# Forward pass of a recurrent-convolution-attention network block followed by two layers

A Trainium2 kernel in raw Bass, and a series of changes to it. Each change is traced through the code, then its result is given.

A first section runs once and a layer section runs twice in `Fori` loops, and the blocks of the scalar, vector and tensor engines walk the same sequence of stages. Weight units pass through a ring of three slots: the sync engine loads `raw`, the scalar engine writes the rounded part `hi`, the vector engine writes the remainder `lo`, and the tensor engine multiplies with both parts into the PSUM tensors `acc` and `work`. Each `norm` squares rows on the scalar engine, takes inverse roots on gpsimd, scales on the vector engine and transposes on the tensor engine, leaving `xT_hi` and `xT_lo` as operands. Attention is a list of jobs, two in flight, whose buffers alternate by `n % 2`. Counting semaphores order the engines, with most thresholds computed by `Section.at` from the section, the layer and the index of the step.

## The inputs

The reference program's inputs, by name, type and shape:

~~~text
x: float32 [1, 256, 1024]
mem: float32 [1, 256, 1024]
ffn1_norm: float32 [1, 1024]
ffn1_w_in: float32 [1, 1024, 5632]
ffn1_w_out: float32 [1, 2816, 1024]
mix_norm: float32 [1, 1024]
mem_norm: float32 [1, 1024]
w_in: float32 [1, 1024, 2048]
lru_conv_w: float32 [1, 4, 512]
lru_conv_b: float32 [1, 512]
lru_a_w: float32 [1, 8, 64, 64]
lru_a_b: float32 [1, 8, 64]
lru_x_w: float32 [1, 8, 64, 64]
lru_x_b: float32 [1, 8, 64]
lru_lambda: float32 [1, 512]
moba_q_norm: float32 [1, 64]
moba_k_norm: float32 [1, 64]
mem_w_kv: float32 [1, 1024, 512]
mem_q_norm: float32 [1, 64]
mem_k_norm: float32 [1, 64]
w_out: float32 [1, 1024, 1024]
ffn2_norm: float32 [1, 1024]
ffn2_w_in: float32 [1, 1024, 5632]
ffn2_w_out: float32 [1, 2816, 1024]
mem_2: float32 [1, 256, 1024]
positions_2: int32 [1, 256]
ffn1_norm_pre_2: float32 [2, 1024]
ffn1_norm_post_2: float32 [2, 1024]
ffn1_w_in_2: float32 [2, 1024, 5632]
ffn1_w_out_2: float32 [2, 2816, 1024]
mix_norm_pre_2: float32 [2, 1024]
mix_norm_post_2: float32 [2, 1024]
mem_norm_2: float32 [2, 1024]
w_mix_in_2: float32 [2, 1024, 6424]
conv_w_2: float32 [2, 3, 512]
cmp_pos_k_2: float32 [2, 32, 64]
cmp_pos_v_2: float32 [2, 32, 64]
cmp_k_w1_2: float32 [2, 2048, 256]
cmp_k_b1_2: float32 [2, 256]
cmp_k_w2_2: float32 [2, 256, 64]
cmp_v_w1_2: float32 [2, 2048, 256]
cmp_v_b1_2: float32 [2, 256]
cmp_v_w2_2: float32 [2, 256, 64]
w_mem_kv_2: float32 [2, 1024, 1024]
w_branch_conv_2: float32 [2, 512, 1024]
w_branch_nsa_2: float32 [2, 512, 1024]
w_branch_mem_2: float32 [2, 512, 1024]
w_mix_out_2: float32 [2, 1024, 1024]
ffn2_norm_pre_2: float32 [2, 1024]
ffn2_norm_post_2: float32 [2, 1024]
ffn2_w_in_2: float32 [2, 1024, 5632]
ffn2_w_out_2: float32 [2, 2816, 1024]
~~~

## The kernel

This version passes the check below. Parts that the changes do not touch are left out, as marked.

~~~python
from contextlib import ExitStack
import numpy as np
import concourse.bass as bass
from concourse import mybir
F32 = mybir.dt.float32
F32R = mybir.dt.float32r
I32 = mybir.dt.int32
ALU = mybir.AluOpType
ACT = mybir.ActivationFunctionType
AX_X = mybir.AxisListType.X
P = 128
T = 256
TT = T // P
D = 1024
KD = D // P
D_FF = 2816
LAYERS = 2
EPS = 1e-6
NEG = -1e30
BIG = 3e38
HD = 64
MEM_HD = 128
LRU_TILES = 4
LRU_C = 8.0
CONV_W = 4
CONV2_W = 3
CMP_BLOCK, CMP_STRIDE = 32, 16
N_CMP = T // CMP_STRIDE - 1
CMP_PAIRS = CMP_BLOCK // 2
GROUPS = 2
NSA_HEADS = 8
GATES = 3 * NSA_HEADS
ROT = 8
ROPE_THETA = 500000.0
UNIT = 2048
RING = 3
CHUNK = 256
CHUNKS = D_FF // CHUNK
FFN_UNITS = 3 * CHUNKS
# ... lines 40 to 45 left out
L_CONV = L_FFN1 + FFN_UNITS
L_KV, L_Q, L_KVS, L_QMEM, L_MERGE = L_CONV + 6, L_CONV + 7, L_CONV + 9, L_CONV + 11, L_CONV + 13
L_CMPK = L_MERGE + 12
L_CMPV, L_BR = L_CMPK + 2, L_CMPK + 4
L_OUT = L_BR + 6
L_FFN2 = L_OUT + 4
L_UNITS = L_FFN2 + FFN_UNITS
assert B1_UNITS % RING == 0 and L_UNITS % RING == 0
UNITS = B1_UNITS + LAYERS * L_UNITS
# ... lines 55 to 59 left out
S_GATE, S_ROT, S_PLAIN, S_KC, S_VC, S_SMALL = 0, 1, 5, 7, 8, 9
# ... lines 61 to 72 left out
CONST = {}
CONST_N = columns(CONST, [("ident", P), ("causal", 384), ("zero", 1), ("cmp_mask", TT * 16),
                          ("cmp_valid", TT), ("inv_freq", ROT)])
ALIBI_N = 4 * 384
class Section:
    def __init__(self, layer=None):
        self.layer = layer
    def at(self, first, per_layer, k):
        return k if self.layer is None else self.layer * per_layer + (first + k)
    def unit(self, n):
        return self.at(B1_UNITS, L_UNITS, n)
    def landed(self, n):
        return self.at(16 * B1_UNITS // RING, 16 * L_UNITS // RING, 16 * (n // RING + 1))
    def small(self, f):
        return self.at(S1_SMALL, S_SMALL, f)
    def fill(self, f):
        return self.at(F1_FILLS, F_FILLS, f)
# ... lines 90 to 93 left out
    def __init__(self, eng, sem, first, per_layer):
        self.eng, self.sem, self.totals = eng, sem, (first, per_layer)
    def enter(self, sec):
        self.sec, self.n = sec, 0
# ... lines 98 to 101 left out
    def after(self, value):
        self.eng.wait_ge(self.sem, value)
    def link(self, ins):
        self.after(self.mark(ins))
# ... lines 106 to 108 left out
class Job:
    def __init__(self, q, k, v, bias, scale, keys, causal, m, row, tile, first, last, factor=None):
        self.q, self.k, self.v, self.bias, self.scale = q, k, v, bias, scale
        self.keys, self.causal, self.m, self.row = keys, causal, m, row
        self.tile, self.first, self.last, self.factor = tile, first, last, factor
        self.key_tiles = -(-keys // P)
        self.tile_done = last and (m == P or row > 0)
    def width(self, i):
        return min(self.keys, P * (i + 1)) if self.causal else self.keys
    def rows(self, kt):
        return min(P, self.keys - P * kt)
    def span(self, kt):
        return P * kt if self.causal else 0
    def blocks(self):
        return [(kt, i, T * kt + P * i - self.span(kt))
                for kt in range(self.key_tiles) for i in range(TT) if P * i >= self.span(kt)]
    def pt_width(self):
        return T * self.key_tiles - sum(self.span(kt) for kt in range(self.key_tiles))
def build(nc, stream, x_in, mem1_in, mem2_in, pos_in, const_in, alibi_in, out):
    with ExitStack() as ctx:
# ... lines 129 to 134 left out
        def place(name, shape, start, dtype=F32):
            return nc.alloc_sbuf_tensor_at(name, shape, dtype, offset=start).ap()
        def new(name, shape, dtype=F32):
            return place(name, shape, room(4 * int(np.prod(shape[1:]))), dtype)
        raw = new("raw", [P, RING, UNIT])
        hi = new("hi", [P, RING, UNIT], F32R)
        lo = new("lo", [P, RING, UNIT], F32R)
        x = new("x", [P, TT, D])
        r_scaled = room(8192)
        xs = place("xs", [P, TT, D], r_scaled)
        heads1 = place("heads1", [P, TT, 16, HD], r_scaled)
        rot = place("rot", [P, TT, 16, HD], r_scaled)
        xT_hi = new("xT_hi", [P, KD, T], F32R)
        xT_lo = new("xT_lo", [P, KD, T], F32R)
        params = new("params", [P, 2 * UNIT])
        r_memk = room(4096)
        memkT = place("memkT", [P, 4, T], r_memk)
        lru_y = place("lru_y", [P, LRU_TILES, T], r_memk)
        memv = new("memv", [P, TT, 512])
        r_big = room(24576)
        mem_in = place("mem_in", [P, TT, D], r_big)
        lru_in = place("lru_in", [P, LRU_TILES, T + CONV_W - 1], r_big)
        lru_xb = place("lru_xb", [P, LRU_TILES, T], r_big + 4160)
        lru_r = place("lru_r", [P, LRU_TILES, T], r_big + 4160 + 4096)
        lru_i = place("lru_i", [P, LRU_TILES, T], r_big + 4160 + 2 * 4096)
        lru_a = place("lru_a", [P, LRU_TILES, T], r_big + 4160 + 3 * 4096)
        conv_in = place("conv_in", [P, 3 * 4 * T], r_big)
        conv_v = place("conv_v", [P, 4, T + CONV2_W - 1], r_big + 12288)
        conv_y = place("conv_y", [P, 4, T], r_big + 12288 + 4160)
        merge = place("merge", [P, 3 * KD * T], r_big)
        merged_hi = place("merged_hi", [P, KD, T], r_big, F32R)
        merged_lo = place("merged_lo", [P, KD, T], r_big + 8192, F32R)
        r_mix = room(24576)
        mix_hi = place("mix_hi", [P, KD, T], r_mix, F32R)
        mix_lo = place("mix_lo", [P, KD, T], r_mix + 8192, F32R)
        alibi = place("alibi", [P, 4, 384], r_mix + 16384)
# ... lines 171 to 181 left out
        qT = place("qT", [P, 4, T], r_qT)
        lru_g = place("lru_g", [P, LRU_TILES, T], r_qT)
        hT_hi = place("hT_hi", [P, 2, T], r_qT, F32R)
        hT_lo = place("hT_lo", [P, 2, T], r_qT + 2048, F32R)
# ... lines 186 to 188 left out
        merged = place("merged", [P, KD, T], r_headT)
        qmemT = new("qmemT", [P, 4, T])
        v_sb = new("v_sb", [P, TT, 2, P])
        r_prob = room(4096)
        prob = place("prob", [P, 2, TT, T], r_prob)
        lru_m = place("lru_m", [P, LRU_TILES, T], r_prob)
        silu_a = place("silu_a", [P, TT, CHUNK], r_prob)
        h_sb = place("h_sb", [P, TT, CHUNK], r_prob + 2048)
# ... lines 197 to 200 left out
        q_sb = place("q_sb", [P, TT, 512], r_pT)
        const = new("const", [P, CONST_N])
        gw_hi = place("gw_hi", [P, KD, GATES], r_pT, F32R)
        gw_lo = place("gw_lo", [P, KD, GATES], r_pT + 4 * KD * GATES, F32R)
        hid = [new(f"hid{c}", [P, 2, GROUPS * N_CMP]) for c in range(2)]
        kcT = new("kcT", [P, GROUPS * N_CMP])
        vc = new("vc", [P, GROUPS, HD])
        gates = new("gates", [P, TT, GATES])
        pos_i = new("pos_i", [P, TT], I32)
        angle = new("angle", [P, 6, TT * ROT])
        trig = new("trig", [P, 2, TT, ROT])
        sums = new("sums", [P, 32])
        var = new("var", [P, 32])
        rstd = new("rstd", [P, 32])
        ysums = new("ysums", [P, TT, 2])
        neg_half = new("neg_half", [P, 32])
        soft = new("soft", [P, 2, 3, TT])
        lam_t = new("lam_t", [P, 7, LRU_TILES])
        def cst(name):
            at, n = CONST[name]
            return const[:, at:at + n]
        def b1p(name):
            at, n = B1P[name]
            return params[:, at:at + n]
        def lp(name):
            at, n = LP[name]
            return params[:, at:at + n]
        ident = cst("ident")
        causal = cst("causal")
        cmp_mask = cst("cmp_mask").rearrange("p (i n) -> p i n", i=TT)
        def psum(name):
            return ctx.enter_context(nc.psum_tensor(name, [P, 4, 512], F32))
        acc = psum("acc")
        work = psum("work")
        def sem(name):
            return ctx.enter_context(nc.semaphore(name))
        landed = [sem(f"landed{s}") for s in range(RING)]
        hi_ready, lo_ready, unit_used = sem("hi_ready"), sem("lo_ready"), sem("unit_used")
        const_in_sem, x_loaded, mem_loaded = sem("const_loaded"), sem("x_loaded"), sem("mem_loaded")
        half_set = sem("half_set")
        sq_ready, pow_asked, pow_ready = sem("sq_ready"), sem("pow_asked"), sem("pow_ready")
# ... lines 242 to 244 left out
        hT_ready, hThi_ready, hTlo_ready = sem("hT_ready"), sem("hThi_ready"), sem("hTlo_ready")
        ysq_ready, x_ready = sem("ysq_ready"), sem("x_ready")
        small_ready, evac_done = sem("small_ready"), sem("evac_done")
        qk_ready, scored, exp_ready, p_ready = sem("qk_ready"), sem("scored"), sem("exp_ready"), sem("p_ready")
# ... lines 249 to 267 left out
        POWS = (5, 7)
        JOBS = (8, 28)
        TILES = (4, 8)
        def jobs_of(sec):
            if sec.layer is None:
                def head(kind, h):
                    return headT[HD * (h % 2):HD * (h % 2) + HD, 2 * kind + h // 2, :]
                made = []
                for h in range(4):
                    made.append(Job(
                        q=lambda i, h=h: head(0, h)[:, P * i:P * i + P], k=lambda n, h=h: head(1, h)[:, 0:n],
                        v=lambda kt, h=h: v_sb[:, kt, h // 2, HD * (h % 2):HD * (h % 2) + HD],
                        bias=lambda i, n, h=h: alibi[:, h, P * i:P * i + n], scale=HD ** -0.5, keys=T,
                        causal=True, m=HD, row=HD * (h % 2), tile=h // 2, first=True, last=True))
                for h in range(4):
                    made.append(Job(
                        q=lambda i, h=h: head(2, h)[:, P * i:P * i + P], k=lambda n, h=h: head(3, h)[:, 0:n],
                        v=lambda kt, h=h: memv[:, kt, T + HD * h:T + HD * h + HD],
                        bias=lambda i, n: cst("zero").to_broadcast([P, n]), scale=HD ** -0.5, keys=T,
                        causal=False, m=HD, row=HD * (h % 2), tile=2 + h // 2, first=True, last=True))
                return made
            made = []
            for h in range(NSA_HEADS):
                g, pair, row = h // (NSA_HEADS // GROUPS), h // 2, HD * (h % 2)
                rows = slice(row, row + HD)
                common = dict(scale=HD ** -0.5, m=HD, row=row, tile=pair)
                made.append(Job(
                    q=lambda i, rows=rows, pair=pair: qT[rows, pair, P * i:P * i + P],
                    k=lambda n, rows=rows, g=g: kcT[rows, N_CMP * g:N_CMP * g + n],
                    v=lambda kt, g=g: vc[0:N_CMP, g, :], bias=lambda i, n: cmp_mask[:, i, 0:n], keys=N_CMP,
                    causal=False, first=True, last=False,
                    factor=lambda i, h=h: gates[:, i, 3 * h:3 * h + 1], **common))
                for s in range(2):
                    made.append(Job(
                        q=lambda i, rows=rows, pair=pair: headT[rows, pair, P * i:P * i + P],
                        k=lambda n, rows=rows, g=g, s=s: headT[rows, 4 + 2 * s + g, 0:n],
                        v=lambda kt, g=g, s=s: v_sb[:, kt, s, HD * g:HD * g + HD],
                        bias=lambda i, n: causal[:, P * i:P * i + n], keys=T, causal=True,
                        first=False, last=s == 1,
                        factor=lambda i, h=h, s=s: gates[:, i, 3 * h + 1 + s:3 * h + 2 + s], **common))
            for h in range(4):
                made.append(Job(
                    q=lambda i, h=h: qmemT[:, h, P * i:P * i + P], k=lambda n, h=h: memkT[:, h, 0:n],
                    v=lambda kt, h=h: memv[:, kt, MEM_HD * h:MEM_HD * h + MEM_HD],
                    bias=lambda i, n: cst("zero").to_broadcast([P, n]), scale=MEM_HD ** -0.5, keys=T, causal=False, m=MEM_HD,
                    row=0, tile=4 + h, first=True, last=True))
            return made
        def tile_bank(t):
            return (acc, work)[t % 2][:, 3, 0:T]
        def tile_dst(sec, t):
            if sec.layer is None:
                return mix_hi[:, 4 + t, :], mix_lo[:, 4 + t, :]
            return br_hi[1 + t // 4][:, t % 4, :], br_lo[1 + t // 4][:, t % 4, :]
        @block.sync
        def _(sp):
            for s in range(RING):
                sp.dma_start(raw[:, s, :], stream[s]).then_inc(landed[s], 16)
            with sp.Fori(1, UNITS // RING) as turn:
                for s in range(RING):
                    sp.wait_ge(lo_ready, turn * RING + (s - RING + 1))
                    sp.dma_start(raw[:, s, :], stream[turn * RING + s]).then_inc(landed[s], 16)
            sp.wait_ge(x_ready, 12 * (1 + LAYERS))
            sp.dma_start(out.rearrange("(i p) d -> p i d", p=P), x).then_inc(stored, 16)
            sp.wait_ge(stored, 16)
        @block.gpsimd
        def _(pool):
            nc.gpsimd.memset(neg_half, -0.5).then_inc(half_set, 1)
            pool.dma_start(mem_in, mem1_in.rearrange("(i p) d -> p i d", p=P)).then_inc(mem_loaded, 16)
            pool.wait_ge(half_set, 1)
            def inverse_roots(sec, widths):
                for k, n in enumerate(widths):
                    pool.wait_ge(pow_asked, sec.at(*POWS, k + 1))
                    nc.gpsimd.tensor_tensor(rstd[:, 0:n], var[:, 0:n], neg_half[:, 0:n], ALU.pow).then_inc(pow_ready, 1)
            inverse_roots(Section(), [TT, TT, TT, 32, TT])
            with pool.Fori(0, LAYERS) as layer:
                pool.wait_ge(x_ready, layer * 12 + 8)
                pool.dma_start(mem_in, mem2_in.rearrange("(i p) d -> p i d", p=P)).then_inc(mem_loaded, 16)
                inverse_roots(Section(layer), [TT] * 7)
        @block.scalar
        def _(act):
            def split_high(sec, n, trip=0):
                s = n % RING
                wait(act, unit_used, sec.unit(n - RING + 1) + trip * RING)
                act.wait_ge(landed[s], sec.landed(n) + trip * 16)
                nc.scalar.activation(hi[:, s, :], raw[:, s, :], ACT.Copy).then_inc(hi_ready, 1)
            def copy_params(sec, n):
                act.wait_ge(landed[n % RING], sec.landed(n))
                nc.scalar.activation(params[:, n * UNIT:n * UNIT + 1024], raw[:, n % RING, 0:1024], ACT.Copy).then_inc(hi_ready, 1)
            def norm(sec, k, src, gain):
                for i in range(TT):
                    if k > 0:
                        wait(act, x_ready, sec.at(12, 12, 4 * (k - 2) + 2 * i + 2 if k > 1 else 0))
                    nc.scalar.activation(xs[:, i, :], src[:, i, :], ACT.Square, accum_out=sums[:, i:i + 1]).then_inc(sq_ready, 1)
                for kt in range(KD):
                    act.wait_ge(xT_ready, sec.at(16, 16, 4 * k + kt // 2 + 1))
                    nc.scalar.activation(xT_hi[:, kt, :], acc[:, kt // 2, T * (kt % 2):T * (kt % 2) + T], ACT.Copy,
                                         scale=gain[:, kt:kt + 1]).then_inc(xhi_ready, 1)
            def ffn(sec, u0, k, more):
                c0 = sec.at(2 * CHUNKS, 2 * CHUNKS, k * CHUNKS)
                def silu(j, n, trip=0):
                    for i in range(TT):
                        if i == 0:
                            act.wait_ge(ab_ready, c0 + j + 1)
                        else:
                            act.wait_ge(unit_used, sec.unit(n + 1) + trip * RING)
                        nc.scalar.activation(silu_a[:, i, :], work[:, i, 0:CHUNK], ACT.Silu).then_inc(silu_ready, 1)
                def high_hT(j):
                    act.wait_ge(hT_ready, c0 + j + 1)
                    nc.scalar.activation(hT_hi.rearrange("p f t -> p (f t)"), work[:, 2, :], ACT.Copy).then_inc(hThi_ready, 1)
                split_high(sec, u0 + 2)
                split_high(sec, u0 + 3)
                silu(0, u0 + 1)
                with act.Fori(1, CHUNKS - 1) as j:
                    high_hT(j - 1)
                    split_high(sec, u0 + 1, j)
                    split_high(sec, u0 + 2, j)
                    silu(j, u0, j)
                    split_high(sec, u0 + 3, j)
                last = CHUNKS - 1
                high_hT(last - 1)
                split_high(sec, u0 + 3 * last + 1)
                split_high(sec, u0 + 3 * last + 2)
                silu(last, u0 + 3 * last)
                if more:
                    split_high(sec, u0 + FFN_UNITS)
                high_hT(last)
                if more:
                    split_high(sec, u0 + FFN_UNITS + 1)
            def post_sums(sec, n, r):
                act.wait_ge(unit_used, sec.unit(n + 1))
                for b in range(4):
                    i, c = b // 2, b % 2
                    nc.scalar.activation(xs[:, i, 512 * c:512 * c + 512], acc[:, b, :], ACT.Square,
                                         accum_out=ysums[:, i, c:c + 1]).then_inc(ysq_ready, 1)
            def by_unit(sec, f, n, trip=0):
# ... lines 403 to 409 left out
            def attention(sec):
                jobs = jobs_of(sec)
                def exps(n, job):
                    for i in range(TT):
                        act.wait_ge(scored, sec.at(2 * JOBS[0], 2 * JOBS[1], 2 * n + i + 1))
                        p = prob[:, n % 2, i, 0:job.width(i)]
                        nc.scalar.activation(p, p, ACT.Exp, bias=soft[:, n % 2, 0, i:i + 1], scale=-1.0,
                                             accum_out=soft[:, n % 2, 1, i:i + 1]).then_inc(exp_ready, 1)
                def copy_pT(n, job):
                    act.wait_ge(pT_ready, sec.at(*JOBS, n + 1))
                    r, w = job.rows(0), job.pt_width()
                    nc.scalar.activation(probT[0:r, n % 2, 0:w], acc[0:r, 2, 0:w], ACT.Copy).then_inc(pT_copied, 1)
                def high_tile(job):
                    act.wait_ge(tile_ready, sec.at(*TILES, job.tile + 1))
                    nc.scalar.activation(tile_dst(sec, job.tile)[0], tile_bank(job.tile),
                                         ACT.Copy).then_inc(tile_hi, 1)
                exps(0, jobs[0])
                for n, job in enumerate(jobs):
                    if n + 1 < len(jobs):
                        exps(n + 1, jobs[n + 1])
                    copy_pT(n, job)
                    if n and jobs[n - 1].tile_done:
                        high_tile(jobs[n - 1])
                high_tile(jobs[-1])
            act.dma_start(x, x_in.rearrange("(i p) d -> p i d", p=P)).then_inc(x_loaded, 16)
            act.dma_start(const, const_in).then_inc(const_in_sem, 16)
            act.dma_start(pos_i, pos_in).then_inc(const_in_sem, 16)
            act.dma_start(alibi.rearrange("p h n -> p (h n)"), alibi_in).then_inc(const_in_sem, 16)
            sec = Section()
            copy_params(sec, 0)
            act.wait_ge(lo_ready, 1)
            act.wait_ge(trig_asked, 1)
            nc.scalar.activation(trig.rearrange("p c i r -> p (c i r)"), angle[:, 4:6, :].rearrange("p c n -> p (c n)"),
                                 ACT.Sin).then_inc(trig_ready, 1)
            act.wait_ge(lam_asked, 1)
            nc.scalar.activation(lam_t[:, 1, :], lam_t[:, 0, :], ACT.Exp).then_inc(lam_exp, 1)
            act.wait_ge(mem_loaded, 16)
            split_high(sec, B1_MEM)
            split_high(sec, B1_MEM + 1)
            norm(sec, 0, mem_in, b1p("g_mem"))
            split_high(sec, B1_MEM + 2)
            split_high(sec, B1_MEM + 3)
# ... lines 452 to 488 left out
            act.wait_ge(evac_done, F1_GATE + 2)
            for ct in range(LRU_TILES):
                nc.scalar.activation(lru_a[:, ct, :], lru_r[:, ct, :], ACT.Exp, scale=lam_t[:, 5, ct:ct + 1])
                ins = nc.scalar.activation(lru_m[:, ct, :], lru_r[:, ct, :], ACT.Tanh, scale=lam_t[:, 6, ct:ct + 1])
            ins.then_inc(lru_a_ready, 1)
            act.wait_ge(m2_ready, 1)
            nc.scalar.activation(lru_r, lru_m, ACT.Sqrt).then_inc(mult_ready, 1)
            act.wait_ge(lruy_ready, 1)
            nc.scalar.activation(mix_hi[:, 0:LRU_TILES, :], lru_y, ACT.Copy).then_inc(lruhi_ready, 1)
            attention(sec)
            for w in range(4):
                split_high(sec, B1_OUT + w + 2)
            norm(sec, 3, x, b1p("g_ffn2"))
            ffn(sec, B1_FFN2, 1, False)
            with act.Fori(0, LAYERS) as layer:
                sec = Section(layer)
                act.wait_ge(x_ready, layer * 12 + 12)
                copy_params(sec, 0)
                copy_params(sec, 1)
                act.wait_ge(lo_ready, sec.unit(2))
                split_high(sec, L_MEM)
                split_high(sec, L_MEM + 1)
                nc.scalar.activation(gw_hi.rearrange("p k n -> p (k n)"), lp("gate_w"), ACT.Copy).then_inc(gwhi_ready, 1)
                act.wait_ge(mem_loaded, layer * 16 + 32)
                norm(sec, 0, mem_in, lp("g_mem"))
                for w in range(2):
                    split_high(sec, L_MEM + w + 2)
# ... lines 516 to 597 left out
        def _(dve):
# ... lines 599 to 603 left out
            def copy_params(sec, n):
                dve.wait_ge(hi_ready, sec.unit(n + 1))
                nc.vector.tensor_copy(params[:, n * UNIT + 1024:(n + 1) * UNIT], raw[:, n % RING, 1024:UNIT]).then_inc(lo_ready, 1)
            def norm(sec, k, p, src, gain):
                dve.wait_ge(sq_ready, sec.at(8, 8, 2 * k + 2))
                nc.vector.tensor_scalar(var[:, 0:TT], sums[:, 0:TT], 1.0 / D, EPS, ALU.mult, ALU.add).then_inc(pow_asked, 1)
                dve.wait_ge(pow_ready, sec.at(*POWS, p + 1))
                for i in range(TT):
                    nc.vector.tensor_scalar(xs[:, i, :], src[:, i, :], rstd[:, i:i + 1], None, ALU.mult).then_inc(xs_ready, 1)
                for kt in range(KD):
                    if kt % 2 == 0:
                        dve.wait_ge(xhi_ready, sec.at(32, 32, 8 * k + kt + 2))
                    nc.vector.scalar_tensor_tensor(xT_lo[:, kt, :], acc[:, kt // 2, T * (kt % 2):T * (kt % 2) + T],
                                                   gain[:, kt:kt + 1], xT_hi[:, kt, :].bitcast(F32), ALU.mult,
                                                   ALU.subtract).then_inc(xlo_ready, 1)
            def ffn(sec, u0, k, more):
                c0 = sec.at(2 * CHUNKS, 2 * CHUNKS, k * CHUNKS)
                def gated(j):
                    for i in range(TT):
                        dve.wait_ge(silu_ready, (c0 + j) * 2 + (i + 1))
                        nc.vector.tensor_tensor(h_sb[:, i, :], silu_a[:, i, :], work[:, i, CHUNK:2 * CHUNK], ALU.mult).then_inc(h_ready, 1)
                def low_hT(j):
                    dve.wait_ge(hThi_ready, c0 + j + 1)
                    nc.vector.tensor_tensor(hT_lo.rearrange("p f t -> p (f t)"), work[:, 2, :],
                                            hT_hi.rearrange("p f t -> p (f t)").bitcast(F32), ALU.subtract).then_inc(hTlo_ready, 1)
                split_low(sec, u0 + 2)
                split_low(sec, u0 + 3)
                gated(0)
                with dve.Fori(1, CHUNKS - 1) as j:
                    low_hT(j - 1)
                    split_low(sec, u0 + 1, j)
                    split_low(sec, u0 + 2, j)
                    gated(j)
                    split_low(sec, u0 + 3, j)
                last = CHUNKS - 1
                low_hT(last - 1)
                split_low(sec, u0 + 3 * last + 1)
                split_low(sec, u0 + 3 * last + 2)
                gated(last)
                if more:
                    split_low(sec, u0 + FFN_UNITS)
                low_hT(last)
                if more:
                    split_low(sec, u0 + FFN_UNITS + 1)
            def residual(sec, n, scale):
                dve.wait_ge(unit_used, sec.unit(n + 1))
                for b in range(4):
                    part = x[:, b // 2, 512 * (b % 2):512 * (b % 2) + 512]
                    nc.vector.scalar_tensor_tensor(part, acc[:, b, :], scale, part, ALU.mult, ALU.add).then_inc(x_ready, 1)
            def post_residual(sec, r, p, scale, gain):
                dve.wait_ge(ysq_ready, sec.at(0, 12, 4 * r + 4))
# ... lines 655 to 658 left out
                for b in range(4):
                    i, c = b // 2, slice(512 * (b % 2), 512 * (b % 2) + 512)
                    marks.append(step.mark(nc.vector.scalar_tensor_tensor(
                        xs[:, i, c], acc[:, b, :], rstd[:, i:i + 1], gain[:, c], ALU.mult, ALU.mult)))
                for b in range(4):
                    i, c = b // 2, slice(512 * (b % 2), 512 * (b % 2) + 512)
                    step.after(marks[b])
                    nc.vector.scalar_tensor_tensor(x[:, i, c], xs[:, i, c], scale, x[:, i, c], ALU.mult, ALU.add).then_inc(x_ready, 1)
            def attention(sec):
                jobs = jobs_of(sec)
                def score(n, job):
                    dve.wait_ge(qk_ready, sec.at(*JOBS, n + 1))
                    for i in range(TT):
                        w = job.width(i)
                        nc.vector.tensor_tensor_reduce(
                            out=prob[:, n % 2, i, 0:w], in0=acc[:, n % 2, T * i:T * i + w], in1=job.bias(i, w),
                            scale=-job.scale, scalar=BIG, op0=ALU.add, op1=ALU.min,
                            accum_out=soft[:, n % 2, 0, i:i + 1]).then_inc(scored, 1)
                def normalise(n, job):
                    dve.wait_ge(exp_ready, sec.at(2 * JOBS[0], 2 * JOBS[1], 2 * n + 2))
                    step.link(nc.vector.reciprocal(soft[:, n % 2, 2, :], soft[:, n % 2, 1, :]))
                    for i in range(TT):
                        p = prob[:, n % 2, i, 0:job.width(i)]
                        if job.factor is None:
                            ins = nc.vector.tensor_scalar(p, p, soft[:, n % 2, 2, i:i + 1], None, ALU.mult)
                        else:
                            ins = nc.vector.tensor_scalar(p, p, soft[:, n % 2, 2, i:i + 1], job.factor(i), ALU.mult, ALU.mult)
                        ins.then_inc(p_ready, 1)
                def low_tile(job):
                    dve.wait_ge(tile_hi, sec.at(*TILES, job.tile + 1))
                    high, low = tile_dst(sec, job.tile)
                    nc.vector.tensor_tensor(low, tile_bank(job.tile), high.bitcast(F32),
                                            ALU.subtract).then_inc(tile_lo, 1)
                score(0, jobs[0])
                for n, job in enumerate(jobs):
                    if n + 1 < len(jobs):
                        score(n + 1, jobs[n + 1])
                    normalise(n, job)
                    if n and jobs[n - 1].tile_done:
                        low_tile(jobs[n - 1])
                low_tile(jobs[-1])
            sec = Section()
            step.enter(sec)
            copy_params(sec, 0)
            dve.wait_ge(const_in_sem, 48)
            step.link(nc.vector.tensor_copy(angle[:, 0, 0:TT], pos_i))
            for i in range(TT):
# ... lines 706 to 734 left out
            split_low(sec, B1_MEM + 1)
            norm(sec, 0, 0, mem_in, b1p("g_mem"))
            split_low(sec, B1_MEM + 2)
            split_low(sec, B1_MEM + 3)
# ... lines 739 to 782 left out
            step.link(nc.vector.tensor_tensor(lru_y, lru_a, lru_a, ALU.mult))
            nc.vector.scalar_tensor_tensor(lru_m, lru_y, 1.0, lru_m, ALU.add, ALU.mult).then_inc(m2_ready, 1)
            dve.wait_ge(evac_done, F1_GATE + 4)
            step.link(nc.vector.tensor_tensor(lru_xb, lru_xb, lru_i, ALU.mult))
# ... lines 787 to 791 left out
            step.link(ins)
            nc.vector.tensor_tensor(lru_y, lru_m, lru_g, ALU.mult).then_inc(lruy_ready, 1)
            dve.wait_ge(lruhi_ready, 1)
            nc.vector.tensor_tensor(mix_lo[:, 0:LRU_TILES, :], lru_y, mix_hi[:, 0:LRU_TILES, :].bitcast(F32),
# ... lines 796 to 917 left out
        def _(pe):
# ... lines 919 to 934 left out
            def rows(sec, n, f):
                for i in range(TT):
                    bank_free(sec, f + i)
                for half in range(2):
                    parts_ready(sec, n + half)
                    for i in range(TT):
                        last = rows_half(n + half, half, i, work[:, (f + i) % 3, :], xT_hi, xT_lo)
                    last.then_inc(unit_used, 1)
            def channels(sec, n, f, trip=0):
                s = n % RING
                bank_free(sec, f, trip)
                parts_ready(sec, n, trip)
                for c in range(2):
                    for kt in range(KD):
                        w = slice(P * (KD * c + kt), P * (KD * c + kt) + P)
                        last = product(work[:, f % 3, T * c:T * c + T], hi[:, s, w], lo[:, s, w],
                                       xT_hi[:, kt, :], xT_lo[:, kt, :], kt == 0, kt == KD - 1)
                last.then_inc(unit_used, 1)
# ... lines 953 to 957 left out
                last.then_inc(small_ready, 1)
            def norm(sec, k):
                pe.wait_ge(xs_ready, sec.at(8, 8, 2 * k + 2))
                for kt in range(KD):
                    for i in range(TT):
                        at = T * (kt % 2) + P * i
                        last = nc.tensor.transpose(acc[:, kt // 2, at:at + P], xs[:, i, P * kt:P * kt + P], ident)
                    if kt % 2:
                        last.then_inc(xT_ready, 1)
                pe.wait_ge(xlo_ready, sec.at(32, 32, 8 * k + 8))
            def ffn(sec, u0, k, before):
                c0 = sec.at(2 * CHUNKS, 2 * CHUNKS, k * CHUNKS)
                pe.wait_ge(evac_done, sec.fill(before))
                def chunk_in(n, j, trip, first=False):
                    for half in range(2):
                        parts_ready(sec, n + half, trip)
                        for i in range(TT):
                            if half == 0 and not first:
                                pe.wait_ge(h_ready, (c0 + j) * 2 + (i - 1))
                            last = rows_half(n + half, half, i, work[:, i, :], xT_hi, xT_lo)
                            if half == 1 and i == 0:
                                last.then_inc(ab_ready, 1)
                        last.then_inc(unit_used, 1)
                def chunk_out(n, j, trip, first=False, final=False):
                    s = n % RING
                    pe.wait_ge(hTlo_ready, c0 + j + 1)
                    parts_ready(sec, n, trip)
                    for i in range(TT):
                        for f in range(2):
                            for c in range(2):
                                w = slice(D * f + 512 * c, D * f + 512 * c + 512)
                                last = product(acc[:, 2 * i + c, :], hT_hi[:, f, P * i:P * i + P], hT_lo[:, f, P * i:P * i + P],
                                               hi[:, s, w], lo[:, s, w], first and f == 0, final and f == 1)
                    last.then_inc(unit_used, 1)
                def turn(j):
                    pe.wait_ge(h_ready, (c0 + j) * 2 + 2)
                    for f in range(2):
                        for i in range(TT):
                            last = nc.tensor.transpose(work[:, 2, T * f + P * i:T * f + P * i + P], h_sb[:, i, P * f:P * f + P], ident)
                    last.then_inc(hT_ready, 1)
                chunk_in(u0, 0, 0, first=True)
                turn(0)
                chunk_in(u0 + 2, 1, 0)
                chunk_out(u0 + 4, 0, 0, first=True)
                turn(1)
                with pe.Fori(2, CHUNKS - 1) as j:
                    chunk_in(u0 - 1, j, j)
                    chunk_out(u0 + 1, j - 1, j)
                    turn(j)
                j = CHUNKS - 1
                chunk_in(u0 + 3 * j - 1, j, 0)
                chunk_out(u0 + 3 * j + 1, j - 1, 0)
                turn(j)
                chunk_out(u0 + FFN_UNITS - 1, j, 0, final=True)
            def output(sec, n, a_hi, a_lo):
                for c in range(2):
                    for half in range(2):
                        parts_ready(sec, n + 2 * c + half)
                        for i in range(TT):
                            last = rows_half(n + 2 * c + half, half, i, acc[:, 2 * i + c, :], a_hi, a_lo)
                        last.then_inc(unit_used, 1)
            def attention(sec):
                jobs = jobs_of(sec)
                def scores(n, job):
                    if n >= 2:
                        pe.wait_ge(scored, sec.at(2 * JOBS[0], 2 * JOBS[1], 2 * n - 2))
                    for i in range(TT):
                        w = job.width(i)
                        last = nc.tensor.matmul(acc[:, n % 2, T * i:T * i + w], job.q(i), job.k(w), start=True, stop=True)
                    last.then_inc(qk_ready, 1)
                def turn(n, job):
# ... lines 1029 to 1031 left out
                    for kt, i, at in job.blocks():
                        r = job.rows(kt)
                        last = nc.tensor.transpose(acc[0:r, 2, at:at + P], prob[:, n % 2, i, P * kt:P * kt + r], ident)
                    last.then_inc(pT_ready, 1)
                def values(n, job):
                    pe.wait_ge(pT_copied, sec.at(*JOBS, n + 1))
                    if job.first and job.tile >= 2:
                        pe.wait_ge(tile_lo, sec.at(*TILES, job.tile - 1))
                    at = 0
                    for kt in range(job.key_tiles):
                        r, span = job.rows(kt), job.span(kt)
                        y = tile_bank(job.tile)[job.row:job.row + job.m, span:T]
                        last = nc.tensor.matmul(y, job.v(kt), probT[0:r, n % 2, at:at + T - span],
                                                start=job.first and kt == 0, stop=job.last and kt == job.key_tiles - 1)
                        at += T - span
                    if job.tile_done:
                        last.then_inc(tile_ready, 1)
                scores(0, jobs[0])
                for n, job in enumerate(jobs):
                    if n + 1 < len(jobs):
                        scores(n + 1, jobs[n + 1])
                    turn(n, job)
                    values(n, job)
                pe.wait_ge(tile_lo, sec.at(*TILES, jobs[-1].tile + 1))
            sec = Section()
            pe.wait_ge(const_in_sem, 48)
            pe.wait_ge(lo_ready, 1)
            pe.sem_inc(unit_used, 1)
            norm(sec, 0)
            rows(sec, B1_MEM, F1_MEM)
            norm(sec, 1)
            ffn(sec, B1_FFN1, 0, F1_QK)
            norm(sec, 2)
            rows(sec, B1_QK, F1_QK)
            rows(sec, B1_VC, F1_VC)
            for w in range(2):
                channels(sec, B1_LRU_X + w, F1_LRU_X + w)
            for w in range(2):
                channels(sec, B1_LRU_G + w, F1_LRU_G + w)
            pe.wait_ge(heads_ready, 1)
            for kind in range(4):
                transposes(sec, F1_HEADS + kind, lambda c, i: heads1[:, i, 4 * kind + 2 * c:4 * kind + 2 * c + 2, :].rearrange("p h d -> p (h d)"))
            pe.wait_ge(xb_ready, 2)
# ... lines 1075 to 1078 left out
                    weights = b1p("a_w" if w < 2 else "x_w")[:, P * ct:P * ct + P]
                    last = nc.tensor.matmul(work[:, (F1_GATE + w) % 3, T * c:T * c + T], weights, lru_xb[:, ct, :],
                                            start=True, stop=True)
                last.then_inc(small_ready, 1)
            pe.wait_ge(evac_done, F1_HEADS + 4)
            attention(sec)
            pe.wait_ge(lrulo_ready, 1)
            output(sec, B1_OUT, mix_hi, mix_lo)
            norm(sec, 3)
            ffn(sec, B1_FFN2, 1, F1_FILLS)
            with pe.Fori(0, LAYERS) as layer:
                sec = Section(layer)
                pe.wait_ge(unit_used, sec.unit(0))
                pe.wait_ge(lo_ready, sec.unit(2))
                pe.sem_inc(unit_used, 2)
                norm(sec, 0)
                for w in range(2):
                    channels(sec, L_MEM + w, F_MEMK + w)
                rows(sec, L_MEM + 2, F_MEMV)
                norm(sec, 1)
                ffn(sec, L_FFN1, 0, F_CONV)
                norm(sec, 2)
                with pe.Fori(0, 2) as trip:
                    for w in range(3):
                        channels(sec, L_CONV + w, F_CONV + w, trip)
                channels(sec, L_KV, F_KV)
                pe.wait_ge(gwlo_ready, layer + 1)
                bank_free(sec, F_GATE)
                for i in range(TT):
                    for kt in range(KD):
                        last = product(work[:, F_GATE % 3, GATES * i:GATES * i + GATES], xT_hi[:, kt, P * i:P * i + P],
                                       xT_lo[:, kt, P * i:P * i + P], gw_hi[:, kt, :], gw_lo[:, kt, :], kt == 0, kt == KD - 1)
                last.then_inc(small_ready, 1)
# ... lines 1112 to 1156 left out
                    for c in range(4):
                        for kt in range(4):
                            at = slice(P * (4 * c + kt), P * (4 * c + kt) + P)
                            last = product(work[:, 2 * (w % 2) + c // 2, T * (c % 2):T * (c % 2) + T], hi[:, n % RING, at],
                                           lo[:, n % RING, at], br_hi[b][:, kt, :], br_lo[b][:, kt, :], kt == 0, kt == 3)
                    last.then_inc(unit_used, 1)
                pe.wait_ge(mlo_ready, layer * 2 + 2)
                output(sec, L_OUT, merged_hi, merged_lo)
                norm(sec, 3)
                ffn(sec, L_FFN2, 1, F_FILLS)
DVE_STEPS = (56, 63)
PI = float(np.float32(np.nextafter(np.float32(np.pi), np.float32(0))))
TURN = float(2 * np.pi)
ROUND = 1.5 * 2.0 ** 23
def turn_parts():
    rest, parts = TURN, []
    for bits in (5, 14, 23):
        part = np.floor(rest * 2.0 ** bits) / 2.0 ** bits
        parts.append(float(part))
        rest -= part
    return parts + [float(np.float32(rest))]
TURN_PARTS = turn_parts()
# ... lines 1179 to 1196 left out
def by_partition(v):
    return v.reshape(-1, P).T
# ... lines 1199 to 1204 left out
def twice(v):
    return np.concatenate([v, v]).reshape(P, 1)
def block_diagonal(w):
    t = np.zeros((P, LRU_TILES, P), np.float32)
    for n in range(2 * LRU_TILES):
        at = 64 * (n % 2)
        t[at:at + 64, n // 2, at:at + 64] = w[n]
    return t
# ... lines 1213 to 1277 left out
def kernel(**inputs):
# ... lines 1279 to 1282 left out
    ins = [nc.dram_tensor(name, a.shape, mybir.dt.from_np(a.dtype), kind="ExternalInput").ap() for name, a in arrays.items()]
    out = nc.dram_tensor("out", (T, D), F32, kind="ExternalOutput").ap()
# ... lines 1285 to 1288 left out
~~~

## The check

Each version is built for the chip and then run in the instruction-level simulator with its race detector on. The run must end, and the outputs must be finite and agree with the reference within bounds. A version can fail by a data race (a PSUM bank conflict among them), a semaphore race, a deadlock, NaN or inf, wrong values, a read of memory that it has not written, or a refusal by the build. The simulator fills memory that was never written with NaN and refuses most reads of bytes that still belong to an earlier tile.

## Change 1, to the kernel above

~~~diff
--- before.py
+++ after.py
@@ -332,7 +332,6 @@
         @block.gpsimd
         def _(pool):
             nc.gpsimd.memset(neg_half, -0.5).then_inc(half_set, 1)
-            pool.dma_start(mem_in, mem1_in.rearrange("(i p) d -> p i d", p=P)).then_inc(mem_loaded, 16)
             pool.wait_ge(half_set, 1)
             def inverse_roots(sec, widths):
                 for k, n in enumerate(widths):
@@ -340,8 +339,6 @@
                     nc.gpsimd.tensor_tensor(rstd[:, 0:n], var[:, 0:n], neg_half[:, 0:n], ALU.pow).then_inc(pow_ready, 1)
             inverse_roots(Section(), [TT, TT, TT, 32, TT])
             with pool.Fori(0, LAYERS) as layer:
-                pool.wait_ge(x_ready, layer * 12 + 8)
-                pool.dma_start(mem_in, mem2_in.rearrange("(i p) d -> p i d", p=P)).then_inc(mem_loaded, 16)
                 inverse_roots(Section(layer), [TT] * 7)
         @block.scalar
         def _(act):
@@ -431,6 +428,7 @@
                     if n and jobs[n - 1].tile_done:
                         high_tile(jobs[n - 1])
                 high_tile(jobs[-1])
+            act.dma_start(mem_in, mem1_in.rearrange("(i p) d -> p i d", p=P)).then_inc(mem_loaded, 16)
             act.dma_start(x, x_in.rearrange("(i p) d -> p i d", p=P)).then_inc(x_loaded, 16)
             act.dma_start(const, const_in).then_inc(const_in_sem, 16)
             act.dma_start(pos_i, pos_in).then_inc(const_in_sem, 16)
@@ -502,6 +500,8 @@
             ffn(sec, B1_FFN2, 1, False)
             with act.Fori(0, LAYERS) as layer:
                 sec = Section(layer)
+                act.wait_ge(x_ready, layer * 12 + 8)
+                act.dma_start(mem_in, mem2_in.rearrange("(i p) d -> p i d", p=P)).then_inc(mem_loaded, 16)
                 act.wait_ge(x_ready, layer * 12 + 12)
                 copy_params(sec, 0)
                 copy_params(sec, 1)
@@ -964,6 +964,7 @@
                         last = nc.tensor.transpose(acc[:, kt // 2, at:at + P], xs[:, i, P * kt:P * kt + P], ident)
                     if kt % 2:
                         last.then_inc(xT_ready, 1)
+            def operand_ready(sec, k):
                 pe.wait_ge(xlo_ready, sec.at(32, 32, 8 * k + 8))
             def ffn(sec, u0, k, before):
                 c0 = sec.at(2 * CHUNKS, 2 * CHUNKS, k * CHUNKS)
@@ -1058,10 +1059,13 @@
             pe.wait_ge(lo_ready, 1)
             pe.sem_inc(unit_used, 1)
             norm(sec, 0)
+            operand_ready(sec, 0)
             rows(sec, B1_MEM, F1_MEM)
             norm(sec, 1)
+            operand_ready(sec, 1)
             ffn(sec, B1_FFN1, 0, F1_QK)
             norm(sec, 2)
+            operand_ready(sec, 2)
             rows(sec, B1_QK, F1_QK)
             rows(sec, B1_VC, F1_VC)
             for w in range(2):
@@ -1085,6 +1089,7 @@
             pe.wait_ge(lrulo_ready, 1)
             output(sec, B1_OUT, mix_hi, mix_lo)
             norm(sec, 3)
+            operand_ready(sec, 3)
             ffn(sec, B1_FFN2, 1, F1_FILLS)
             with pe.Fori(0, LAYERS) as layer:
                 sec = Section(layer)
@@ -1092,13 +1097,16 @@
                 pe.wait_ge(lo_ready, sec.unit(2))
                 pe.sem_inc(unit_used, 2)
                 norm(sec, 0)
+                operand_ready(sec, 0)
                 for w in range(2):
                     channels(sec, L_MEM + w, F_MEMK + w)
                 rows(sec, L_MEM + 2, F_MEMV)
                 norm(sec, 1)
+                operand_ready(sec, 1)
                 ffn(sec, L_FFN1, 0, F_CONV)
                 norm(sec, 2)
                 with pe.Fori(0, 2) as trip:
+                    operand_ready(sec, 2)
                     for w in range(3):
                         channels(sec, L_CONV + w, F_CONV + w, trip)
                 channels(sec, L_KV, F_KV)
@@ -1163,6 +1171,7 @@
                 pe.wait_ge(mlo_ready, layer * 2 + 2)
                 output(sec, L_OUT, merged_hi, merged_lo)
                 norm(sec, 3)
+                operand_ready(sec, 3)
                 ffn(sec, L_FFN2, 1, F_FILLS)
 DVE_STEPS = (56, 63)
 PI = float(np.float32(np.nextafter(np.float32(np.pi), np.float32(0))))
~~~

The change issues the two `mem_in` loads from the scalar engine's block instead of the gpsimd block, and moves the tensor engine's `xlo_ready` wait out of `norm` into `operand_ready`. Two things are to be checked: whether each `mem_in` load starts only after earlier users of those bytes have finished, and whether every read of `xT_lo` follows an `operand_ready` call for its own norm.

In the scalar block the load of `mem1_in` is now the first instruction, so no earlier user of `mem_in` precedes it, and `act.wait_ge(mem_loaded, 16)` stands ahead of the first `norm`. The load of `mem2_in` follows `act.wait_ge(x_ready, layer * 12 + 8)`. Each section raises `x_ready` 12 times, four per update of `x`, and the second update follows `output`. Thresholds 8 and 20 therefore put the loads behind the previous section's `output`. That call follows a wait for `lrulo_ready` in the first section, and in a layer it reads `merged_hi` and `merged_lo`, which lie in `r_big`.

Each `norm` raises `xlo_ready` 8 times, and `operand_ready(sec, k)` waits for `sec.at(32, 32, 8 * k + 8)`: 8, 16, 24 and 32 within a section. In the first section calls 0 to 3 directly follow norms 0 to 3. In the layer, call 2 heads `with pe.Fori(0, 2) as trip`, ahead of `channels`; its threshold has no `trip` term, so the second trip finds it reached. Every product on `xT_lo` follows its own norm's count.

Verdict: it passes the check.

Result: the version passed the check.

## Change 2, on top of change 1

~~~diff
--- before.py
+++ after.py
@@ -668,6 +668,7 @@
                 jobs = jobs_of(sec)
                 def score(n, job):
                     dve.wait_ge(qk_ready, sec.at(*JOBS, n + 1))
+                    step.link(nc.vector.memset(soft[:, n % 2, 0, :], 0.0))
                     for i in range(TT):
                         w = job.width(i)
                         nc.vector.tensor_tensor_reduce(
@@ -1173,7 +1174,7 @@
                 norm(sec, 3)
                 operand_ready(sec, 3)
                 ffn(sec, L_FFN2, 1, F_FILLS)
-DVE_STEPS = (56, 63)
+DVE_STEPS = (64, 91)
 PI = float(np.float32(np.nextafter(np.float32(np.pi), np.float32(0))))
 TURN = float(2 * np.pi)
 ROUND = 1.5 * 2.0 ** 23
~~~

The change clears `soft[:, n % 2, 0, :]` at the start of each `score`, links that memset through `step`, and sets `DVE_STEPS` to `(64, 91)`. Two things are to be checked: whether `DVE_STEPS` equals the number of marks that each section now makes, and whether the memset comes after the last read of that row by the `exps` of the job two earlier.

`attention` on the vector engine calls `score(0, jobs[0])` and then `score(n + 1, jobs[n + 1])` while `n + 1 < len(jobs)`, one call per job. The first section makes 4 + 4 = 8 jobs. A layer makes 8 heads times 3 jobs plus 4, which is 28. Each call adds one `step.link`, and `link` is `self.after(self.mark(ins))`, one mark. The old totals 56 and 63 grow by 8 and 28 to 64 and 91, the new `DVE_STEPS`, so thresholds in later sections stay in step with the count.

The row `soft[:, n % 2, 0, :]` is read as `bias` by both activations of `exps` for job n-2, each raising `exp_ready`. `normalise(n - 2)` waits for `exp_ready` at 2(n-2)+2, so both reads are over, and it stands before `score(n)` in the vector block. The memset therefore comes after them. The link then holds the two `tensor_tensor_reduce` calls, which write the same row through `accum_out`, until the memset has completed.

Verdict: it passes the check.

Result: the version passed the check.

## Change 3, on top of change 2

~~~diff
--- before.py
+++ after.py
@@ -1098,7 +1098,6 @@
                 pe.wait_ge(lo_ready, sec.unit(2))
                 pe.sem_inc(unit_used, 2)
                 norm(sec, 0)
-                operand_ready(sec, 0)
                 for w in range(2):
                     channels(sec, L_MEM + w, F_MEMK + w)
                 rows(sec, L_MEM + 2, F_MEMV)
~~~

The change removes the `operand_ready(sec, 0)` call between the first `norm` of the layer loop and the `channels` calls on `L_MEM`. Two things are to be checked: whether the waits left in `channels` ensure that `xT_lo` is complete before its first product, and whether `norm(sec, 1)` rewrites `acc` only after the vector engine has finished reading it.

`norm(sec, 0)` now ends after sixteen transposes. The scalar engine writes `xT_hi[:, 0, :]` once the first `xT_ready` of this norm arrives, raised with `kt` = 1, that is after four transposes. The tensor engine issues the other twelve and enters `channels(sec, L_MEM, F_MEMK)`. There `bank_free(sec, f, trip)` is given a fill and `parts_ready(sec, n, trip)` a weight unit; neither is given the norm's index. The scalar engine's `split_high(sec, L_MEM)` even stands ahead of its `norm`, as the vector engine's `split_low(sec, B1_MEM + 1)` does in the first section. The first `product`, `c` = 0 and `kt` = 0, reads `xT_hi[:, 0, :]` with nothing ordering it against the scalar write. `xT_lo` has the same hole, but it is written only after `xhi_ready`, so `xT_hi` is met first.

`acc` is safe: `norm(sec, 1)` waits for `xs_ready` at 4 in this section, raised by vector instructions queued behind the eight `xT_lo` writes in a strict FIFO, and those waited for every `xhi_ready`.

The memory units can be multiplied with operands left by the previous norm, a race on `xT_hi`.

Verdict: it fails with a data race.

Result: the version failed with a data race.

~~~text
RaceCondition: Single-core race (core 0)
WRITE(xT_hi_56) without proper synchronization with prior op READ(xT_hi_56) which is PE instruction #2271, but this WRITE is only synchronized with PE instructions through #2256.
Prior Instruction I-4868 :  PE Matmult out=[dt.float32@work_set:[[2048, 128], [1, 256]]] in=[dt.float32r@xT_hi_56_set:[[2048, 128], [1, 256]], dt.float32r@lo_51_set+4096:[[6144, 128], [1, 128]]] start_tensor_calc=False stop_tensor_calc=False tile_size=(128, 128) tile_position=(0, 0) 
Current Instruction I-653 : ACT Activation wait:S[xT_ready]>=R[Activation_tmp_650] out=[dt.float32r@xT_hi_56_set:[[2048, 128], [1, 256]]] in=[dt.float32@acc_set:[[2048, 128], [1, 256]], 0, dt.float32@params_58_set+3696:[[4096, 128], [1, 1]], 0] func=ActivationFunctionType.Copy  update:S[xhi_ready]++1
~~~

## Change 4, on top of change 1

~~~diff
--- before.py
+++ after.py
@@ -668,6 +668,7 @@
                 jobs = jobs_of(sec)
                 def score(n, job):
                     dve.wait_ge(qk_ready, sec.at(*JOBS, n + 1))
+                    nc.vector.memset(soft[:, n % 2, 2, :], 0.0)
                     for i in range(TT):
                         w = job.width(i)
                         nc.vector.tensor_tensor_reduce(
@@ -1097,7 +1098,6 @@
                 pe.wait_ge(lo_ready, sec.unit(2))
                 pe.sem_inc(unit_used, 2)
                 norm(sec, 0)
-                operand_ready(sec, 0)
                 for w in range(2):
                     channels(sec, L_MEM + w, F_MEMK + w)
                 rows(sec, L_MEM + 2, F_MEMV)
~~~

The change adds an unlinked memset of `soft[:, n % 2, 2, :]` to `score` and removes the layer loop's `operand_ready(sec, 0)` call. Two things are to be checked: whether that memset is ordered against the `normalise` reads and writes of the same row, and whether `channels` on `L_MEM` reads `xT_lo` only after the vector engine has finished writing it.

`normalise(n - 2)` reads `soft[:, n % 2, 2, :]` in two `tensor_scalar` calls, and `score(n)` with the memset follows in the vector engine's strict FIFO queue, behind a wait for `qk_ready` n+1, which the tensor engine raises only after `values(n - 2)` has waited for `pT_copied`. The next write, the `reciprocal` of `normalise(n)`, waits for `exp_ready` at 2n+2. Those counts need `scored`, raised by two reductions queued after the memset. The memset is ordered on both sides.

In the layer loop the tensor engine goes from `norm(sec, 0)` straight to `channels(sec, L_MEM + w, F_MEMK + w)`. The waits there, `bank_free(sec, f, trip)` and `parts_ready(sec, n, trip)`, name a fill and a weight unit, not the norm. The scalar engine writes `xT_hi[:, 0, :]` after the first `xT_ready`, which needs four of the sixteen transposes. The first `product` reads that slice after the other twelve, with no wait on `xhi_ready` or `xlo_ready` between.

Read and write of `xT_hi` are unordered, so the product can use the previous norm's values. `xT_lo`, written only after `xhi_ready`, has the same fault and is met later.

Verdict: it fails with a data race.

Result: the version failed with a data race.

~~~text
RaceCondition: Single-core race (core 0)
WRITE(xT_hi_56) without proper synchronization with prior op READ(xT_hi_56) which is PE instruction #2271, but this WRITE is only synchronized with PE instructions through #2256.
Prior Instruction I-4776 :  PE Matmult out=[dt.float32@work_set:[[2048, 128], [1, 256]]] in=[dt.float32r@xT_hi_56_set:[[2048, 128], [1, 256]], dt.float32r@lo_51_set+4096:[[6144, 128], [1, 128]]] start_tensor_calc=False stop_tensor_calc=False tile_size=(128, 128) tile_position=(0, 0) 
Current Instruction I-653 : ACT Activation wait:S[xT_ready]>=R[Activation_tmp_650] out=[dt.float32r@xT_hi_56_set:[[2048, 128], [1, 256]]] in=[dt.float32@acc_set:[[2048, 128], [1, 256]], 0, dt.float32@params_58_set+3696:[[4096, 128], [1, 1]], 0] func=ActivationFunctionType.Copy  update:S[xhi_ready]++1
~~~

## Change 5, to the kernel above

~~~diff
--- before.py
+++ after.py
@@ -687,7 +687,7 @@
                 def low_tile(job):
                     dve.wait_ge(tile_hi, sec.at(*TILES, job.tile + 1))
                     high, low = tile_dst(sec, job.tile)
-                    nc.vector.tensor_tensor(low, tile_bank(job.tile), high.bitcast(F32),
+                    nc.vector.tensor_tensor(low, acc[:, 3, T * (job.tile % 2):T * (job.tile % 2) + T], high.bitcast(F32),
                                             ALU.subtract).then_inc(tile_lo, 1)
                 score(0, jobs[0])
                 for n, job in enumerate(jobs):
@@ -1040,7 +1040,7 @@
                     at = 0
                     for kt in range(job.key_tiles):
                         r, span = job.rows(kt), job.span(kt)
-                        y = tile_bank(job.tile)[job.row:job.row + job.m, span:T]
+                        y = acc[job.row:job.row + job.m, 3, T * (job.tile % 2) + span:T * (job.tile % 2) + T]
                         last = nc.tensor.matmul(y, job.v(kt), probT[0:r, n % 2, at:at + T - span],
                                                 start=job.first and kt == 0, stop=job.last and kt == job.key_tiles - 1)
                         at += T - span
~~~

The change makes `values` and `low_tile` use halves of bank 3 of `acc` for every tile, in place of `tile_bank`. Two things are to be checked: whether `high_tile` reads the same PSUM location that `values` writes for each tile, and whether the tensor engine stays out of that bank while another engine reads the previous tile from it.

`values` now writes tile 0 to columns 0:256 of `acc` bank 3 and tile 1 to columns 256:512. `high_tile` still reads `tile_bank(job.tile)`, which is `acc[:, 3, 0:T]` for even tiles and `work[:, 3, 0:T]` for odd ones. Even tiles agree; for tile 1 the scalar engine reads a different tensor. That second fault waits until pass n = 4, when `high_tile(jobs[3])` runs.

In the first section jobs 0 and 1 fill tile 0, and job 2 starts tile 1. In pass n = 2 the scalar engine issues `copy_pT(2)` and then `high_tile(jobs[1])`. The copy brings `pT_copied` to 3, which is all `values(2)` needs, because `job.first and job.tile >= 2` is false for tile 1 and no `tile_lo` wait is made. Its matmul writes partitions 0 to 63 of bank 3 while `high_tile` may still be reading tile 0 from the same bank.

The Trainium skill, page "PSUM — Partial Sum Buffer", says two engines on one bank and quadrant collide even at disjoint columns. The two accesses are unordered, a PSUM bank conflict.

Verdict: it fails with a data race.

Result: the version failed with a data race.

~~~text
PsumBankConflict: PSUM bank conflict (core 0): PE WRITE(acc) and the earlier Activation READ(acc) both use PSUM bank 3, partitions 0-31, and nothing orders them: the earlier instruction is Activation instruction #161 and engine PE is only synchronized with Activation instructions through #160. Two engines may not access one 2048-byte PSUM bank within the same 32-partition quadrant at the same time, reads included and whether or not their bytes overlap (here partitions 0-127 on Activation and 0-63 on PE): the bank is one single-ported RAM per partition and the hardware does not arbitrate. On trn2 the NEFF runs to completion and NRT reports TRAINIUM_NC_ERROR_TYPE_PSUM_COLLISION (NRT_EXEC_COMPLETED_WITH_ERR, code 1004), a colliding read can return corrupted data and a colliding Activation or DVE write is mostly dropped; measured for every pairing of a PE write, an Activation read or write and a DVE read or write in one block, clean across quadrants and across banks. Order the two with a semaphore wait, or put them on different banks. (neuron-cc's scheduler fences such pairs, in a pass concourse does not run; Tile serializes the accesses to each PSUM bank.)
[cut]
~~~
